# Two gated feed-forward layers around a state-space and pooling mixer

A Trainium2 kernel in raw Bass, and a series of changes to it. Each change is traced through the code, then its result is given.

The kernel runs five engines under hand-placed semaphores. The sync queue streams weight units into a ring of four `raw` slots, the Scalar engine makes a rounded copy `whi`, and the Vector engine makes the remainder `wlo`, so the Tensor engine can form three products per unit in PSUM. The opening transposes eight tiles of x through `PB[4]` to `PB[7]`, copies them to `xT`, and splits the gain-scaled tiles into `xghi` and `xglo`, while the first four weight units are converted by halves and accumulated in `PB[0]` to `PB[3]`. The later phases are the first feed-forward layer, the mixer, the second feed-forward layer and the final norm. Counting semaphores such as `x_ready`, `xg_hi`, `w_hi`, `w_lo` and `unit_done` order every hand-over between engines and every reuse of a slot or bank.

## The inputs

The reference program's inputs, by name, type and shape:

~~~text
x: float32 [1, 512, 1024]
ffn1_norm: float32 [1, 1024]
ffn1_w_gate: float32 [1, 1024, 2816]
ffn1_w_up: float32 [1, 1024, 2816]
ffn1_w_down: float32 [1, 2816, 1024]
mix_norm: float32 [1, 1024]
w_in: float32 [1, 1024, 3600]
conv_w: float32 [1, 4, 1536]
conv_b: float32 [1, 1536]
dt_bias: float32 [1, 16]
a_log: float32 [1, 16]
d_skip: float32 [1, 16]
ssd_norm: float32 [1, 1024]
pool_w: float32 [1, 4, 256, 256]
pool_scale: float32 [1, 1024]
w_out: float32 [1, 2048, 1024]
ffn2_norm: float32 [1, 1024]
ffn2_w_gate: float32 [1, 1024, 2816]
ffn2_w_up: float32 [1, 1024, 2816]
ffn2_w_down: float32 [1, 2816, 1024]
final_norm: float32 [1024]
~~~

## The kernel

This version passes the check below. Parts that the changes do not touch are left out, as marked.

~~~python
from contextlib import ExitStack
import numpy as np
import concourse.bass as bass
from concourse import mybir
F32 = mybir.dt.float32
F32R = mybir.dt.float32r
ALU = mybir.AluOpType
ACT = mybir.ActivationFunctionType
P = 128
S = 512
D = 1024
DK = D // P
DFF = 2816
FT = DFF // P
EPS = 1e-6
HEADS = 16
HD = D // HEADS
GROUPS = 2
HG = HEADS // GROUPS
LOW = 32
SPLIT = LOW + HEADS
STATE = 128
CH = 128
NC = S // CH
HALF = S // 2
TAPS = 4
CONV = D + 2 * GROUPS * STATE
CT = CONV // P
WINDOWS = (2, 4, 8, 16)
PG = D // len(WINDOWS)
PAD = 16
RING = 4
UB = 8
DOWN = (6, 6, 5, 5)
DOWN0 = (0, 6, 12, 17)
LAST_BANK, LAST_TOKENS, LAST_STAT = (5, 1), (7, 3), (0, 2)
N_GU = 2 * FT
N_DOWN = 4 * DK
M_FFN1 = 0
M_MIX = N_GU + N_DOWN
U_DT = 0
U_CONV = 1
U_Z = U_CONV + CT
U_U = U_Z + DK
U_POOL = U_U + DK
U_OUTP = U_POOL + 2
U_OUTS = U_OUTP + DK
M_FFN2 = M_MIX + U_OUTS + DK
N_UNITS = M_FFN2 + N_GU + N_DOWN
CONV_ORDER = (8, 9, 10, 11, 0, 1, 2, 3, 4, 5, 6, 7)
R_N1, R_MIX, R_N2, R_CW, R_CB = 0, 8, 16, 24, 24 + TAPS * CT
R_SSDN = R_CB + CT
R_PS = R_SSDN + DK
R_ALL = R_PS + DK
POOL_BANKS = (1, 0, 2, 3, 4, 5, 6, 7)
SCRATCH = ("dt", "b0", "b1", "acs", "col", "x0", "x1", "x2", "x3", "state00", "state01", "state02",
           "x4", "x5", "x6", "x7", "state10", "state11", "state12", "stat0", "stat1")
SC = {name: i for i, name in enumerate(SCRATCH)}
U_ORDER = (6, 7, 4, 5, 2, 3, 0, 1)
SPLIT_AT = (12, 14, 15)
def cols(tile):
    return slice(tile * S, (tile + 1) * S) if isinstance(tile, int) else bass.ds(tile * S, S)
def block(tile):
    return slice(tile * P, (tile + 1) * P) if isinstance(tile, int) else bass.ds(tile * P, P)
def one(i):
    return slice(i, i + 1) if isinstance(i, int) else bass.ds(i, 1)
def build(nc, t, out):
    with ExitStack() as ctx:
        def sb(name, shape, dt=F32):
            return ctx.enter_context(nc.sbuf_tensor(name, shape, dt))
        def sem(name):
            return ctx.enter_context(nc.semaphore(name))
# ... lines 73 to 75 left out
        xT = sb("xT", [P, DK * S])
        xghi = sb("xghi", [P, DK * S], F32R)
        xglo = sb("xglo", [P, DK * S], F32R)
        rstd = sb("rstd", [P, S])
        sq = sb("sq", [P, 2, S])
        sumsq = sb("sumsq", [P, S])
        ones = sb("ones", [P, P])
        ident = sb("ident", [P, P])
        causal = sb("causal", [P, P])
        par = sb("par", [P, R_ALL])
        eps = sb("eps", [P, 1])
        inv_count = sb("inv_count", [P, PAD])
        dt_bias = sb("dt_bias", [HEADS, 1])
        a_exp = sb("a_exp", [P, HEADS])
        skip_row = sb("skip_row", [P, HEADS])
        skip_col = sb("skip_col", [P, DK])
        tok_rms = sb("tok_rms", [P, 2, NC])
        base = (nc.sbuf_base + 63) // 64 * 64
        def at(name, offset, shape, dt=F32):
            return nc.alloc_sbuf_tensor_at(name, shape, dt, offset=base + offset)
        KB = 1024
        acthi = at("acthi", 0, [P, FT * S], F32R)
        actlo = at("actlo", 44 * KB, [P, FT * S], F32R)
        xload = at("xload", 0, [P, NC, D])
        prow = at("prow", 16 * KB, [P, P])
        in_diag = at("in_diag", 64 * KB, [P, S])
        in_sq_out = at("in_sq_out", 68 * KB, [P, NC, D])
        in_rms = tok_rms
        gate_buf = at("gate_buf", 88 * KB, [P, 2, D])
        gscaled = gate_buf[:, 0, :].rearrange("p (e s) -> p e s", e=2)
        gsilu = gate_buf[:, 1, :].rearrange("p (e s) -> p e s", e=2)
        gain_out = gate_buf[:, 0, :]
        act32 = at("act32", 96 * KB, [P, 2, S])
        xnew = act32
        xtok = at("xtok", 100 * KB, [P, NC, D])
        xdt = at("xdt", 0, [P, DK, NC, P])
        prev = at("prev", 16 * KB, [P, GROUPS, NC - 1, HG * HD])
        gm = at("gm", 28 * KB, [P, GROUPS, S])
        mixhi = at("mixhi", 0, [P, DK * S], F32R)
        mixlo = at("mixlo", 16 * KB, [P, DK * S], F32R)
        sp0 = [[at(f"sp0{n}{k}", (4 * i + 2 * k) * KB, [P, S], F32R) for k in range(2)] for i, n in enumerate("hl")]
        sp1 = [[at("sp1h0", 16 * KB, [P, S], F32R), at("sp1h1", 18 * KB, [P, S], F32R)],
               [at("sp1l0", 20 * KB, [P, S], F32R), at("sp1l1", 28 * KB, [P, S], F32R)]]
        xsT = at("xsT", 32 * KB, [P, DK * S])
        zT = at("zT", 48 * KB, [P, DK * S])
        sel32 = at("sel32", 48 * KB, [SPLIT, HEADS, P])
        pooled = at("pooled", 64 * KB, [P, DK * S])
        xst = at("xst", 64 * KB, [P, DK // 2, NC - 1, P])
        bT = at("bT", 70 * KB, [P, GROUPS, S])
        btok = at("btok", 74 * KB, [P, GROUPS, S])
        cT = at("cT", 80 * KB, [P, GROUPS, S])
        proj = at("proj", 84 * KB, [P, 2, PAD + S])
        conv = at("conv", 84 * KB + 4224, [P, 2, PAD + S])
# ... lines 129 to 145 left out
        PB = [ctx.enter_context(nc.psum_tensor(f"bank{i}", [P, S], F32)) for i in range(8)]
# ... lines 147 to 195 left out
        def slot(m):
            return m % RING
        def sums_before(p):
            return (DK + 1) * (p - 1) + 1
        def use(m, i):
            return (m // RING) * 16 + 16 + i * 16
        def half(h):
            return slice(h * HALF, (h + 1) * HALF)
        def doublings(i):
            return U_ORDER[i] // 2 + 1
        def pool_output(engine, q):
            if q % 4 == 3:
                engine.wait_ge(unit_done, M_MIX + U_POOL + q // 4 + 1)
            else:
                engine.wait_ge(pool_mm, q + 1 - (q + 1) // 4)
        blk = ctx.enter_context(nc.Block())
        @blk.sync
        def _(sp):
            def fetch(m, i, src, blocks=UB, width=P):
                sp.wait_ge(w_hi, i * RING + (m - RING + 1))
                sp.wait_ge(w_lo, i * RING + (m - RING + 1))
                dst = raw[:, slot(m), 0:blocks, :]
                if width != P:
                    dst = raw[:, slot(m), :, :].rearrange("p (g c) n -> p g (c n)", c=width // P)
                sp.dma_start(dst, src).then_inc(landed[slot(m)], 16)
            def ffn_fetch(f, m0):
                def gate_up(i):
                    for j in range(4):
                        w = (wg, wu)[j % 2][f]
                        c = i * (2 * P) + (j // 2) * P
                        c = slice(c, c + P) if isinstance(c, int) else bass.ds(c, P)
                        fetch(m0 + j, i, w[:, :, c])
                if f:
                    gate_up(0)
                with sp.Fori(1, FT // 2) as i:
                    gate_up(i)
                with sp.Fori(0, DK) as i:
                    for j in range(4):
                        fetch(m0 + N_GU + j, i, wd[f][:, DOWN0[j]:DOWN0[j] + DOWN[j], block(i)], DOWN[j])
            rows = ((t["ffn1_norm"], R_N1), (t["mix_norm"], R_MIX), (t["ffn2_norm"], R_N2),
                    (t["ssd_norm"], R_SSDN), (t["pool_scale"], R_PS), (t["conv_b"], R_CB))
            def row(a, r, landing):
                v = a[0].rearrange("(k p) -> k p", p=P)
                sp.dma_start(prow[r:r + v.shape[0], :], v).then_inc(landing, 16)
            row(*rows[0], norm_landed)
            for pair in (0, 2):
                for lo in (0, UB // 2):
                    ks = slice(lo, lo + UB // 2)
                    for m in (pair, pair + 1):
                        w = (wg, wu)[m % 2][0]
                        landing = half_landed[m] if lo == 0 else landed[m]
                        sp.dma_start(raw[:, m, ks, :], w[:, ks, block(m // 2)]).then_inc(landing, 16)
            for a, r in rows[1:]:
                row(a, r, par_landed)
            sp.dma_start(prow[R_CW:R_CW + TAPS * CT, :],
                         t["conv_w"][0].rearrange("w (k p) -> (w k) p", p=P)).then_inc(par_landed, 16)
            ffn_fetch(0, M_FFN1)
            sp.dma_start(dt_bias[:, :], t["dt_bias"][0].rearrange("(h a) -> h a", a=1)).then_inc(alog_landed, 16)
            sp.dma_start(a_exp[:, :], t["a_log"][0].partition_broadcast(P)).then_inc(alog_landed, 16)
            sp.dma_start(skip_row[:, :], t["d_skip"][0].partition_broadcast(P)).then_inc(alog_landed, 16)
            m = M_MIX
            fetch(m + U_DT, 0, w_in[:, :, T0:T0 + P])
            for i, tile in enumerate(CONV_ORDER):
                fetch(m + U_CONV + i, 0, w_in[:, :, C0 + tile * P:C0 + (tile + 1) * P])
            for i in range(DK):
                fetch(m + U_Z + i, 0, w_in[:, :, Z0 + i * P:Z0 + (i + 1) * P])
            for i, tile in enumerate(U_ORDER):
                fetch(m + U_U + i, 0, w_in[:, :, V0 + tile * P:V0 + (tile + 1) * P])
            for i in range(2):
                fetch(m + U_POOL + i, 0, pool_w[:, 4 - 4 * i:8 - 4 * i, :], width=PG)
            for i in range(DK):
                fetch(m + U_OUTP + i, 0, w_out[:, DK:2 * DK, block(i)])
            for i in range(DK):
                fetch(m + U_OUTS + i, 0, w_out[:, 0:DK, block(i)])
            ffn_fetch(1, M_FFN2)
            for c in range(NC):
                sp.wait_ge((out_even, out_odd)[c % 2], c // 2 + 1)
                sp.dma_start(out[0, block(c), :], xtok[:, c, :]).then_inc(out_landed, 16)
            sp.wait_ge(out_landed, 16 * NC)
        @blk.gpsimd
        def _(pool):
# ... lines 277 to 288 left out
            def sum_squares(p, adds=DK):
                pool.wait_ge(rstd_ready, p)
                pool.memset(sumsq[:, :], 0.0).then_inc(sum_own, 1)
                def add(d, e):
                    pool.wait_ge(sq_ready, d + (DK * (p - 1) + 1))
                    pool.wait_ge(sum_own, d + (sums_before(p) + 1))
                    pool.tensor_tensor(sumsq[:, :], sumsq[:, :], sq[:, e, :], ALU.add).then_inc(sum_own, 1)
                with pool.Fori(0, adds // 2) as i:
                    for e in range(2):
                        add(i * 2 + e, e)
                if adds % 2:
                    add(adds - 1, 0)
            def gates(f):
                with pool.Fori(0, FT // 2) as i:
                    for e in range(2):
                        pool.wait_ge(g_silu, i * 2 + (FT * f + e + 1))
                        pool.wait_ge(rstd_ready, 1 + 2 * f)
                        pool.tensor_tensor(gsilu[:, e, :], gsilu[:, e, :], rstd[:, :], ALU.mult).then_inc(g_r, 1)
# ... lines 307 to 319 left out
            def state_input(j):
                pool.wait_ge(scr_read, SC[f"x{j}"] + 1)
                pool.wait_ge(decay_ready, 1)
                if j >= DK // 2:
                    pool.wait_ge(scr_ready, SC["state02"] + 1)
                w = sm3("wst")[:, 0:NC - 1, 2 * j:2 * j + 2].unsqueeze(3).to_broadcast([P, NC - 1, 2, HD])
                pool.tensor_tensor(
                    xst[:, j % 4, :, :].rearrange("p c (e q) -> p c e q", e=2),
                    xdt[:, j, 0:NC - 1, :].rearrange("p c (e q) -> p c e q", e=2), w, ALU.mult).then_inc(xst_ready, 1)
# ... lines 329 to 372 left out
        def _(act):
            def convert(m, i=0):
                act.wait_ge(landed[slot(m)], use(m, i))
                if not (isinstance(i, int) and m + RING * i < RING):
                    act.wait_ge(unit_done, i * RING + (m - RING + 1))
                act.activation(whi[:, slot(m)], raw[:, slot(m)], ACT.Copy).then_inc(w_hi, 1)
            def norm_hi(p, d, gain):
                act.wait_ge(x_ready, d + (DK * p + 1))
                act.activation(xghi[:, cols(d)], xT[:, cols(d)], ACT.Copy,
                               scale=par[:, one(d + gain)]).then_inc(xg_hi, 1)
            def square(p, d, e, x):
                act.wait_ge(rstd_ready, p)
                act.wait_ge(x_ready, d + (DK * p + 1))
                act.wait_ge(sum_own, d + sums_before(p))
                act.activation(sq[:, e, :], x, ACT.Square).then_inc(sq_ready, 1)
            def rms(p):
                act.wait_ge(stat_ready, p + 1)
                act.activation(sq[:, 0, :], PB[6][:, :], ACT.Sqrt, bias=eps[:, 0:1], scale=1.0 / D).then_inc(std_ready, 1)
            def gate_up(f, m0, i, split=0):
                for j in range(4):
                    e, hidden = j // 2, i * 2 + (FT * f + j // 2)
                    if j % 2 == 0:
                        act.wait_ge(g_scaled, hidden + 1)
                        act.activation(gsilu[:, e, :], gscaled[:, e, :], ACT.Silu).then_inc(g_silu, 1)
                    else:
                        act.wait_ge(act_ready, hidden + 1)
                        act.activation(acthi[:, cols(i * 2 + e)], act32[:, e, :], ACT.Copy).then_inc(act_hi, 1)
                    if j >= split:
                        convert(m0 + j + RING, i)
            for i in range(DK // 2):
                two = slice(2 * i * P, 2 * (i + 1) * P)
                act.dma_start(xload[:, :, two],
                              t["x"][0, :, two].rearrange("(c p) f -> p c f", p=P)).then_inc(x_landed[i], 16)
            act.wait_ge(par_T, 1)
            act.activation(par[:, 0:DK], PB[7][:, 0:DK], ACT.Copy).then_inc(par_ready, 1)
            act.wait_ge(consts, 4)
            act.wait_ge(par_ready, 1)
            def first_hi_half(m, h):
                act.wait_ge((half_landed, landed)[h][m], 16)
                ks = slice(h * (UB // 2), (h + 1) * (UB // 2))
                act.activation(whi[:, m, ks], raw[:, m, ks], ACT.Copy).then_inc((first_hi, w_hi)[h], 1)
            def tile_hi(d):
                norm_hi(0, d, R_N1)
            for d in (0, 1):
                tile_hi(d)
            for m in (0, 1):
                first_hi_half(m, 0)
            for d in (2, 3):
                tile_hi(d)
            for m in (0, 1):
                first_hi_half(m, 1)
            for d in (4, 5, 6, 7):
                tile_hi(d)
            for m in (2, 3):
                for h in range(2):
                    first_hi_half(m, h)
            for c in range(NC):
                act.activation(in_sq_out[:, c, :], xload[:, c, :], ACT.Square,
                               accum_out=in_rms[:, 0, c:c + 1]).then_inc(in_sq, 1)
            act.wait_ge(in_sq, NC)
            act.activation(in_rms[:, 0, :], in_rms[:, 0, :], ACT.Sqrt, bias=eps[:, 0:1],
                           scale=1.0 / D).then_inc(std_ready, 1)
            act.wait_ge(par_T, 2)
            act.activation(par[:, DK:], PB[7][:, DK:R_ALL], ACT.Copy).then_inc(par_ready, 1)
            for m in (RING, RING + 1):
                convert(m)
            gate_up(0, M_FFN1, 0, split=2)
            with act.Fori(1, FT // 2) as i:
                gate_up(0, M_FFN1, i)
            with act.Fori(0, DK // 2) as i:
                for e in range(2):
                    for j in range(4):
                        if j == 3:
                            square(1, i * 2 + e, e, xT[:, cols(i * 2 + e)])
                            norm_hi(1, i * 2 + e, R_MIX)
                        convert(N_GU + 4 * e + j + RING, i * 2)
            M = M_MIX
            rms(1)
            convert(M + U_DT + RING)
            def silu(i):
                tile = CONV_ORDER[i]
                dst = (xsT[:, cols(tile)] if tile < DK else
                       bT[:, tile - DK, :] if tile < DK + GROUPS else cT[:, tile - DK - GROUPS, :])
                act.wait_ge(conv_sum, i + 1)
                act.activation(dst, conv[:, i % 2, PAD:], ACT.Silu).then_inc(silu_done, 1)
            def exps(h):
                act.wait_ge(d_ready, h + 1)
                act.activation(cbuf[:, h % 2, CH:], PB[4 + h % 2][:, CH:], ACT.Exp).then_inc(ea_ready, 1)
                act.activation(ebuf[:, h % 2, :], ebuf[:, h % 2, :], ACT.Exp).then_inc(e_ready, 1)
            for i, tile in enumerate(CONV_ORDER):
# ... lines 463 to 467 left out
                act.activation(conv[:, i % 2, PAD:], proj[:, i % 2, PAD:], ACT.Identity,
                               bias=par[:, R_CB + tile:R_CB + tile + 1],
                               scale=par[:, R_CW + 3 * CT + tile:R_CW + 3 * CT + tile + 1]).then_inc(conv_id, 1)
                act.activation(ebuf[:, i % 2, :], proj[:, i % 2, PAD - 3:PAD + S - 3], ACT.Copy,
                               scale=par[:, R_CW + tile:R_CW + tile + 1]).then_inc(tap_ready, 1)
                if i:
                    silu(i - 1)
                if m == 3:
                    act.wait_ge(alog_landed, 48)
                    act.activation(a_exp[:, :], a_exp[:, :], ACT.Exp).then_inc(aexp_ready, 1)
                    act.wait_ge(abs_ready, 1)
                    act.activation(sm("e"), sm("absv"), ACT.Exp, scale=-1.0).then_inc(exp_ready, 1)
                if m == 5:
                    act.wait_ge(sel_made, 1)
                    act.activation(sel[:, :, :], sel32[:, :, :], ACT.Copy).then_inc(sel_ready, 1)
                if m == 6:
                    act.wait_ge(scr_read, SC["acs"] + 1)
                    act.activation(acs_split[:, :], acsT[:, :], ACT.Copy).then_inc(acs_hi, 1)
                if m == 8:
                    act.wait_ge(decay_in, 1)
# ... lines 488 to 491 left out
            def split_hi(i):
                if i == 3:
                    pool_output(act, 1)
                elif i == 2:
                    act.wait_ge(a_bc, HEADS)
                else:
                    act.wait_ge(y_done, DK)
                for k in range(2):
                    act.wait_ge(pooled_ready, 2 * i + k + 1)
                    act.activation(splits[i][0][k][:, :], pooled[:, cols(U_ORDER[2 * i + k])], ACT.Copy).then_inc(sp_hi, 1)
            for h in range(HEADS):
                convert(M + U_Z + h + RING)
# ... lines 504 to 507 left out
            for g in range(4):
                for d in range(2):
                    q, tile = 2 * g + d, U_ORDER[2 * g + d]
                    pool_output(act, q)
                    act.activation(xghi[:, cols(tile)], PB[POOL_BANKS[q]][:, :], ACT.Copy,
                                   scale=par[:, R_PS + tile:R_PS + tile + 1]).then_inc(pool_hi, 1)
                if g == 0:
                    split_hi(3)
# ... lines 516 to 519 left out
            for j in range(DK):
                act.wait_ge(yg_ready, j + 1)
                if j >= 2:
                    act.wait_ge(ysum_own, 1 + j)
                act.activation(ebuf[:, j % 2, :], xsT[:, cols(j)], ACT.Square).then_inc(ysq_ready, 1)
                if j % 4 == 3:
                    convert(M + U_OUTP + j // 4 + RING)
            convert(M + U_OUTP + 2 + RING)
            convert(M + U_OUTP + 3 + RING)
            for g in range(GROUPS):
                n = SC[f"stat{g}"]
                act.wait_ge(scr_ready, n + 1)
                act.activation(cbuf[:, g, :], PB[2 + n % 2][:, :], ACT.Sqrt,
                               bias=eps[:, 0:1], scale=1.0 / (HG * HD)).then_inc(grms_ready, 1)
            for i in range(4):
                for j in (2 * i, 2 * i + 1):
                    act.wait_ge(yn_ready, j + 1)
                    act.activation(mixhi[:, cols(j)], xsT[:, cols(j)], ACT.Copy,
                                   scale=par[:, R_SSDN + j:R_SSDN + j + 1]).then_inc(mix_hi, 1)
                convert(M + U_OUTP + 4 + i + RING)
            with act.Fori(0, 2) as i:
# ... lines 541 to 550 left out
            def down(i, last=False):
                for e in range(1 if last else 2):
                    for j in range(4):
                        convert(M_FFN2 + N_GU + 4 * e + j + RING, i * 2)
                        if j == 3:
                            square(3, i * 2 + e, e, xnew[:, e, :])
# ... lines 557 to 560 left out
            for h in range(2):
                act.wait_ge(half_ready, h + 1)
                act.activation(sq[:, 1, half(h)], xnew[:, 1, half(h)], ACT.Square).then_inc(half_sq, 1)
                two = slice(2 * h, 2 * h + 2)
                act.wait_ge(tstat, h + 1)
                act.activation(tok_rms[:, 0, two], PB[LAST_STAT[h]][:, 0:2], ACT.Sqrt,
                               bias=eps[:, 0:1], scale=1.0 / D).then_inc(tstd, 1)
                act.wait_ge(trstd, h + 1)
                act.wait_ge(tok_read, DK + h)
                c = 2 * h + 1
                act.activation(xtok[:, c, :], xtok[:, c, :], ACT.Copy, scale=tok_rms[:, 1, c:c + 1]).then_inc(out_odd, 1)
        @blk.vector
        def _(dve):
            chain = [0]
            def link(ins):
                chain[0] += 1
                ins.then_inc(dve_own, 1)
                dve.wait_ge(dve_own, chain[0])
            def convert(m, i=0):
                dve.wait_ge(w_hi, i * RING + (m + 1))
                dve.tensor_tensor(wlo[:, slot(m)], raw[:, slot(m)], whi[:, slot(m)].bitcast(F32),
                                  ALU.subtract).then_inc(w_lo, 1)
            def norm_lo(p, d, gain):
                dve.wait_ge(xg_hi, d + (DK * p + 1))
                dve.scalar_tensor_tensor(out=xglo[:, cols(d)], in0=xT[:, cols(d)], scalar=par[:, one(d + gain)],
                                         in1=xghi[:, cols(d)].bitcast(F32), op0=ALU.mult,
                                         op1=ALU.subtract).then_inc(xg_lo, 1)
            def inverse(p):
                dve.wait_ge(std_ready, p + 1)
                dve.reciprocal(rstd[:, :], sq[:, 0, :]).then_inc(rstd_ready, 1)
                dve.wait_ge(rstd_ready, p + 1)
            def gate_up(f, m0, i, split=0):
                for j in range(4):
                    e, hidden = j // 2, i * 2 + (FT * f + j // 2)
                    dve.wait_ge(unit_done, i * RING + (m0 + j + 1))
                    if j % 2 == 0:
                        dve.tensor_tensor(gscaled[:, e, :], PB[j][:, :], rstd[:, :], ALU.mult).then_inc(g_scaled, 1)
                    else:
                        dve.wait_ge(g_r, hidden + 1)
                        dve.tensor_tensor(act32[:, e, :], PB[j][:, :], gsilu[:, e, :], ALU.mult).then_inc(act_ready, 1)
                        dve.wait_ge(act_hi, hidden + 1)
                        dve.tensor_tensor(actlo[:, cols(i * 2 + e)], act32[:, e, :],
                                          acthi[:, cols(i * 2 + e)].bitcast(F32), ALU.subtract).then_inc(act_lo, 1)
                    if j >= split:
                        convert(m0 + j + RING, i)
            def move(d):
                dve.wait_ge(x_in, d + 1)
                dve.tensor_copy(xT[:, cols(d)], PB[4 + d % 4][:, :]).then_inc(x_ready, 1)
            def first_lo_half(m, h):
                dve.wait_ge((first_hi, w_hi)[h], m + 1)
                ks = slice(h * (UB // 2), (h + 1) * (UB // 2))
                dve.tensor_tensor(wlo[:, m, ks], raw[:, m, ks], whi[:, m, ks].bitcast(F32),
                                  ALU.subtract).then_inc((first_lo, w_lo)[h], 1)
            for d in (0, 1):
                move(d)
            for d in (0, 1):
                norm_lo(0, d, R_N1)
            for m in (0, 1):
                first_lo_half(m, 0)
            for d in (2, 3):
                move(d)
            for d in (2, 3):
                norm_lo(0, d, R_N1)
            for m in (0, 1):
                first_lo_half(m, 1)
            for pair in ((4, 5), (6, 7)):
                for d in pair:
                    move(d)
                for d in pair:
                    norm_lo(0, d, R_N1)
            for m in (2, 3):
                for h in range(2):
                    first_lo_half(m, h)
            dve.wait_ge(std_ready, 1)
            dve.reciprocal(in_rms[:, 1, :], in_rms[:, 0, :]).then_inc(in_inv, 1)
            dve.wait_ge(in_inv, 1)
            for c in range(NC):
                dve.tensor_scalar(in_diag[:, block(c)], ident[:, :], in_rms[:, 1, c:c + 1], None,
                                  ALU.mult).then_inc(in_diags, 1)
            dve.wait_ge(stat_ready, 1)
            dve.tensor_copy(rstd[:, :], PB[6][:, :]).then_inc(rstd_ready, 1)
            dve.wait_ge(rstd_ready, 1)
            for m in (RING, RING + 1):
                convert(m)
            gate_up(0, M_FFN1, 0, split=2)
            with dve.Fori(1, FT // 2) as i:
                gate_up(0, M_FFN1, i)
            with dve.Fori(0, DK // 2) as i:
                for e in range(2):
                    for j in range(4):
                        d = i * 2 + e
                        if j == 3:
                            dve.wait_ge(unit_done, i * 8 + (N_GU + 4 * e + 4))
                            dve.scalar_tensor_tensor(out=xT[:, cols(d)], in0=PB[4 + e][:, :], scalar=0.5,
                                                     in1=xT[:, cols(d)], op0=ALU.mult, op1=ALU.add).then_inc(x_ready, 1)
                            norm_lo(1, d, R_MIX)
                        convert(N_GU + 4 * e + j + RING, i * 2)
            M = M_MIX
            def scratch(n):
                dve.wait_ge(scr_ready, n + 1)
                return PB[2 + n % 2]
            def project(q, dst):
                dve.wait_ge(unit_done, M + q + 1)
                rows = dst.shape[0]
                dve.tensor_tensor(dst, PB[q % 2][0:rows, :], rstd[0:rows, :], ALU.mult).then_inc(proj_read, 1)
# ... lines 666 to 687 left out
            def x_times_dt(j):
                w = sm3("dt")[:, :, 2 * j:2 * j + 2].unsqueeze(3).to_broadcast([P, NC, 2, HD])
                dve.tensor_tensor(xdt[:, j, :, :].rearrange("p c (e q) -> p c e q", e=2),
                                  scratch(SC[f"x{j}"])[:, :].rearrange("p (c e q) -> p c e q", c=NC, e=2),
                                  w, ALU.mult).then_inc(scr_read, 1)
# ... lines 693 to 705 left out
            def difference(h):
                dve.wait_ge(a_bc, h + 1)
                if h >= 2:
                    dve.wait_ge(y_done, h // 2 * 2)
                for c in range(NC):
                    exponent = dve.tensor_scalar(ebuf[:, h % 2, block(c)], PB[4 + h % 2][:, block(c)],
                                                 sm3("acs")[:, c, h:h + 1], 0.0, ALU.subtract, ALU.min)
                exponent.then_inc(d_ready, 1)
            def weigh(h):
                g = h // HG
                dve.wait_ge(e_ready, h + 1)
                dve.tensor_tensor(ebuf[:, h % 2, :], ebuf[:, h % 2, :], gm[:, g, :], ALU.mult).then_inc(m_ready, 1)
                dve.wait_ge(ea_ready, h + 1)
                dve.tensor_tensor(cbuf[:, h % 2, CH:], cbuf[:, h % 2, CH:], cT[:, g, CH:], ALU.mult).then_inc(ce_ready, 1)
            def skip(p):
                dve.wait_ge(y_done, 2 * p + 2)
                dve.scalar_tensor_tensor(out=xsT[:, cols(p)], in0=xsT[:, cols(p)],
                                         scalar=skip_col[:, p:p + 1], in1=PB[6 + p % 2][:, :],
                                         op0=ALU.mult, op1=ALU.add).then_inc(y_read, 1)
            def pool_mean(i):
                tile = U_ORDER[i]
                n = WINDOWS[tile // 2] - 1
                total = conv[:, (doublings(i) - 1) % 2, :]
                frame = proj[:, i % 2, :]
                dve.wait_ge(win_ready, i + 1)
                dve.scalar_tensor_tensor(out=pooled[:, tile * S + n:(tile + 1) * S], in0=total[:, PAD + n:],
                                         scalar=1.0 / (n + 1), in1=frame[:, PAD + n:], op0=ALU.mult, op1=ALU.subtract)
                head = pooled[:, tile * S:tile * S + n]
                link(dve.tensor_tensor(head, total[:, PAD:PAD + n], inv_count[:, 0:n], ALU.mult))
                dve.tensor_tensor(head, head, frame[:, PAD:PAD + n], ALU.subtract).then_inc(pooled_ready, 1)
            def split_lo(i):
                for k in range(2):
                    dve.wait_ge(sp_hi, 2 * i + k + 1)
                    dve.tensor_tensor(splits[i][1][k][:, :], pooled[:, cols(U_ORDER[2 * i + k])],
                                      splits[i][0][k][:, :].bitcast(F32), ALU.subtract).then_inc(sp_lo, 1)
# ... lines 741 to 873 left out
            with dve.Fori(0, 2) as i:
                for j in range(4):
                    d = i * 4 + j
                    dve.wait_ge(unit_done, d + (M + U_OUTS + 1))
                    dve.tensor_tensor(xT[:, cols(d)], PB[4 + j % 2][:, :], xT[:, cols(d)], ALU.add).then_inc(x_ready, 1)
                    norm_lo(2, d, R_N2)
                    convert(M + U_OUTS + j + RING, i)
# ... lines 881 to 884 left out
            def tokens(d, e):
                dve.wait_ge(tok_ready, d + 1)
                dve.tensor_tensor(xtok[:, :, block(d)], PB[6 + e][:, :].rearrange("p (c f) -> p c f", c=NC),
                                  gain_out[:, block(d)].unsqueeze(1).to_broadcast([P, NC, P]), ALU.mult).then_inc(tok_read, 1)
            def down(i, last=False):
                for e in range(1 if last else 2):
                    d = i * 2 + e
                    for j in range(4):
                        m = N_GU + 4 * e + j
                        if j == 1 and not (isinstance(i, int) and i == 0 and e == 0):
                            tokens(d - 1, 1 - e)
                        if j == 3:
                            dve.wait_ge(unit_done, i * 8 + (M_FFN2 + m + 1))
                            if not (isinstance(i, int) and i == 0):
                                dve.wait_ge(sq_ready, d + (2 * DK - 1))
                            dve.scalar_tensor_tensor(out=xnew[:, e, :], in0=PB[4 + e][:, :], scalar=0.5,
                                                     in1=xT[:, cols(d)], op0=ALU.mult, op1=ALU.add).then_inc(x_ready, 1)
                        convert(M_FFN2 + m + RING, i * 2)
            dve.wait_ge(gain_landed, 16)
# ... lines 904 to 910 left out
            for h in range(2):
# ... lines 912 to 917 left out
                dve.tensor_tensor(xtok[:, two, block(d)],
                                  PB[LAST_TOKENS[h]][:, 0:HALF].rearrange("p (c f) -> p c f", c=2),
                                  gain_out[:, block(d)].unsqueeze(1).to_broadcast([P, 2, P]), ALU.mult).then_inc(tok_read, 1)
                dve.wait_ge(tstd, h + 1)
                dve.reciprocal(tok_rms[:, 1, two], tok_rms[:, 0, two]).then_inc(trstd, 1)
# ... lines 923 to 927 left out
        def _(pe):
            def products(bank, m, i, blocks, hi, lo, k0, first=True, last=True, ready=None,
                         order=None, midway=None, width=P):
                pe.wait_ge(w_hi, i * RING + (m + 1))
# ... lines 932 to 944 left out
            def stat(p):
                pe.wait_ge(sum_own, sums_before(p) + DK + 1)
                pe.matmul(PB[6][:, :], ones[:, :], sumsq[:, :], start=True, stop=True).then_inc(stat_ready, 1)
            def gate_up(f, m0, i):
                first = isinstance(i, int)
                for j in range(4):
                    if not first:
                        pe.wait_ge((g_scaled, act_ready)[j % 2], i * 2 + (FT * f + j // 2 - 1))
                    products(PB[j][:, :], m0 + j, i, UB, xghi, xglo, 0,
                             ready=(xg_lo, DK * 2 * f) if first and j == 0 else None)
                    if first and j == 0:
                        stat(2 * f)
            def down(f, m0, i, behind=None, tiles=2):
                for e in range(tiles):
                    d = i * 2 + e
                    for j in range(4):
                        if j == 0:
                            if isinstance(i, int) and i == 0:
                                pe.wait_ge(x_ready, DK * (2 * f + 1))
                            else:
                                pe.wait_ge(x_ready, d + (DK * (2 * f + 1) - 1))
                        pe.wait_ge(act_lo, FT * f + DOWN0[j] + DOWN[j])
                        products(PB[4 + e][:, :], m0 + N_GU + 4 * e + j, i * 2, DOWN[j], acthi, actlo, DOWN0[j],
                                 first=j == 0, last=j == 3)
                        if j == 0 and behind and not (isinstance(i, int) and i == 0 and e == 0):
                            behind(d - 1, 1 - e)
            pe.wait_ge(consts, 4)
            pe.wait_ge(norm_landed, 16)
            pe.transpose(PB[7][:, 0:DK], prow[0:DK, :], ident[0:DK, 0:DK]).then_inc(par_T, 1)
            def x_tile(d):
                pe.wait_ge(x_landed[d // 2], 16)
                if d == 3:
                    pe.wait_ge(par_ready, 1)
                if d >= 4:
                    pe.wait_ge(x_ready, d - 3)
                for c in range(NC):
                    mm = pe.transpose(PB[4 + d % 4][:, block(c)], xload[:, c, block(d)], ident[:, :])
                mm.then_inc(x_in, 1)
            def part(m, *ks):
                bank = PB[m][:, :]
                h = ks[0] // (UB // 2)
                pe.wait_ge((first_hi, w_hi)[h], m + 1)
                for k in ks:
                    pe.wait_ge(xg_hi, k + 1)
                    pe.matmul(bank, whi[:, m, k, :], xghi[:, cols(k)], start=k == 0, stop=False)
                for k in ks:
                    pe.wait_ge(xg_lo, k + 1)
                    pe.matmul(bank, whi[:, m, k, :], xglo[:, cols(k)], start=False, stop=False)
                pe.wait_ge((first_lo, w_lo)[h], m + 1)
                for k in ks:
                    mm = pe.matmul(bank, wlo[:, m, k, :], xghi[:, cols(k)], start=False, stop=k == DK - 1)
                if ks[-1] == DK - 1:
                    mm.then_inc(unit_done, 1)
            for k in (0, 2, 4, 6):
                for d in (k, k + 1):
                    x_tile(d)
                for m in (0, 1):
                    part(m, k, k + 1)
            pe.wait_ge(par_landed, 16 * 6)
            pe.wait_ge(x_ready, DK)
            pe.transpose(PB[7][:, 0:R_ALL], prow[0:R_ALL, :], ident[0:R_ALL, 0:R_ALL]).then_inc(par_T, 1)
            part(2, 0, 1, 2, 3)
            part(2, 4, 5, 6, 7)
            pe.wait_ge(in_diags, NC)
            pe.matmul(PB[6][:, :], ones[:, :], in_diag[:, :], start=True, stop=True).then_inc(stat_ready, 1)
            part(3, 0, 1, 2, 3)
            part(3, 4, 5, 6, 7)
            with pe.Fori(1, FT // 2) as i:
                gate_up(0, M_FFN1, i)
            down(0, M_FFN1, 0)
            with pe.Fori(1, DK // 2) as i:
                down(0, M_FFN1, i)
            M = M_MIX
            def scratch(n):
                if n >= 2:
                    pe.wait_ge(scr_read, n - 1)
                return PB[2 + n % 2]
            def project(m, ready=None, midway=None):
                if m >= 2:
                    pe.wait_ge(proj_read, m - 1)
                products(PB[m % 2][:, :], M + m, 0, UB, xghi, xglo, 0, ready=ready, midway=midway)
            def chunks_to_tokens(bank, src, width=P, off=0, rows=P):
                for c in range(NC):
                    mm = pe.transpose(bank[:, off + c * width:off + (c + 1) * width], src[:, block(c)],
                                      ident[0:rows, 0:rows])
                return mm
            def x_to_tokens(j):
                pe.wait_ge(silu_done, 4 + j + 1)
                chunks_to_tokens(scratch(SC[f"x{j}"]), xsT[:, cols(j)]).then_inc(scr_ready, 1)
            def state_products(g, c):
                pe.wait_ge(xst_ready, 4 * (g + 1))
                pe.matmul(scratch(SC[f"state{g}{c}"])[:, :].rearrange("p (j f) -> p j f", j=4), btok[:, g, block(c)],
                          xst[:, :, c, :], start=True, stop=True).then_inc(scr_ready, 1)
            def decay_rows(h):
                if h < 2:
                    pe.wait_ge(gm_ready, h + 1)
                else:
                    pe.wait_ge(ea_ready, h - 1)
                pe.matmul(PB[4 + h % 2][:, :], sel[:, h, :], acs_split[:, :], start=True, stop=True).then_inc(a_bc, 1)
# ... lines 1044 to 1060 left out
            def first_states():
                state_products(0, 0)
                state_products(0, 1)
# ... lines 1064 to 1112 left out
            for g in range(4):
# ... lines 1114 to 1119 left out
                for d in range(2):
# ... lines 1121 to 1125 left out
                    for k in range(2):
# ... lines 1127 to 1129 left out
                        mm = pe.matmul(bank, wlo[:, slot(m), b, :], hi[k][:, :], start=False, stop=k == 1)
                    mm.then_inc(unit_done if q % 4 == 3 else pool_mm, 1)
            for d in range(DK):
                if d >= 2:
# ... lines 1134 to 1141 left out
            with pe.Fori(0, 2) as i:
                for j in range(4):
                    d = i * 4 + j
                    pe.wait_ge(x_ready, d + (2 * DK - 1))
                    products(PB[4 + j % 2][:, :], M + U_OUTS + j, i, UB, mixhi, mixlo, 0,
                             ready=(mix_lo, 0) if j == 0 else None)
# ... lines 1148 to 1150 left out
            def to_tokens(d, e):
                pe.wait_ge(x_ready, d + (3 * DK + 1))
                if not (isinstance(d, int) and d < 2):
                    pe.wait_ge(tok_read, d - 1)
                for c in range(NC):
                    mm = pe.transpose(PB[6 + e][:, block(c)], xnew[:, e, block(c)], ident[:, :])
                mm.then_inc(tok_ready, 1)
# ... lines 1158 to 1161 left out
            def finish(h):
# ... lines 1163 to 1172 left out
                mm.then_inc(tstat, 1)
            pe.wait_ge(x_ready, 4 * DK - 2)
            pe.wait_ge(tok_read, DK - 2)
            for h in range(2):
# ... lines 1177 to 1195 left out
_INS = ["x", "ffn1_norm", "ffn1_w_gate", "ffn1_w_up", "ffn1_w_down", "mix_norm", "w_in", "conv_w", "conv_b",
        "dt_bias", "a_log", "d_skip", "ssd_norm", "pool_w", "pool_scale", "w_out", "ffn2_norm",
        "ffn2_w_gate", "ffn2_w_up", "ffn2_w_down", "final_norm"]
def kernel(**inputs):
    import concourse.bacc as bacc
    from concourse.bass_utils import run_bass_kernel_spmd
    nc = bacc.Bacc("TRN2", target_bir_lowering=False, num_devices=1, dynamic_dma_scratch_size=1024)
    arrays, aps = {}, {}
    for name in _INS:
        a = np.ascontiguousarray(inputs[name])
        arrays["in_" + name] = a
        aps[name] = nc.dram_tensor("in_" + name, a.shape, mybir.dt.from_np(a.dtype), kind="ExternalInput").ap()
    out = nc.dram_tensor("out", (1, S, D), F32, kind="ExternalOutput").ap()
    build(nc, aps, out)
    return run_bass_kernel_spmd(nc, [arrays], core_ids=[0]).results[0]["out"]
~~~

## The check

Each version is built for the chip and then run in the instruction-level simulator with its race detector on. The run must end, and the outputs must be finite and agree with the reference within bounds. A version can fail by a data race (a PSUM bank conflict among them), a semaphore race, a deadlock, NaN or inf, wrong values, a read of memory that it has not written, or a refusal by the build. The simulator fills memory that was never written with NaN and refuses most reads of bytes that still belong to an earlier tile.

## Change 1, to the kernel above

~~~diff
--- before.py
+++ after.py
@@ -238,13 +238,12 @@
                 v = a[0].rearrange("(k p) -> k p", p=P)
                 sp.dma_start(prow[r:r + v.shape[0], :], v).then_inc(landing, 16)
             row(*rows[0], norm_landed)
-            for pair in (0, 2):
-                for lo in (0, UB // 2):
-                    ks = slice(lo, lo + UB // 2)
-                    for m in (pair, pair + 1):
-                        w = (wg, wu)[m % 2][0]
-                        landing = half_landed[m] if lo == 0 else landed[m]
-                        sp.dma_start(raw[:, m, ks, :], w[:, ks, block(m // 2)]).then_inc(landing, 16)
+            for lo in (0, UB // 2):
+                ks = slice(lo, lo + UB // 2)
+                for m in range(RING):
+                    w = (wg, wu)[m % 2][0]
+                    landing = half_landed[m] if lo == 0 else landed[m]
+                    sp.dma_start(raw[:, m, ks, :], w[:, ks, block(m // 2)]).then_inc(landing, 16)
             for a, r in rows[1:]:
                 row(a, r, par_landed)
             sp.dma_start(prow[R_CW:R_CW + TAPS * CT, :],
~~~

The change issues the first-half weight loads of all four raw slots before any second-half load, where each pair of slots was completed in turn. Two things are to be checked: whether half_landed[m] and landed[m] each still count exactly the half of raw slot m whose readers wait on them, and whether the eight loads still fill every half of every slot once from the right columns.

The new loops pair `lo` in (0, 4) with `m` in 0 to 3. `landing = half_landed[m] if lo == 0 else landed[m]` gives each of eight semaphores one load and so one +16. `first_hi_half` waits for 16 on `(half_landed, landed)[h][m]` and reads blocks 0-3 for h = 0 and 4-7 for h = 1, the blocks that load wrote. With one load per semaphore, 16 cannot be made up of parts of two. The Vector engine reads `raw` only behind `first_hi` or `w_hi`. The next increment of `landed[0]` is a `fetch` that waits for `w_hi` and `w_lo` at 1, and `convert(RING)` asks `use(4, 0)` = 32, which is 16 + 16.

The four slots times two halves make eight disjoint destinations, each named once. The source is `w[:, ks, block(m // 2)]` with `w = (wg, wu)[m % 2][0]`: slots 0 and 1 take gate and up columns 0-127, slots 2 and 3 columns 128-255. Neither expression depends on the loop order, and none of the eight loads waits on anything, so only arrival times move.

Verdict: it passes the check.

Result: the version passed the check.

## Change 2, on top of change 1

~~~diff
--- before.py
+++ after.py
@@ -99,7 +99,6 @@
         xload = at("xload", 0, [P, NC, D])
         prow = at("prow", 16 * KB, [P, P])
         in_diag = at("in_diag", 64 * KB, [P, S])
-        in_sq_out = at("in_sq_out", 68 * KB, [P, NC, D])
         in_rms = tok_rms
         gate_buf = at("gate_buf", 88 * KB, [P, 2, D])
         gscaled = gate_buf[:, 0, :].rearrange("p (e s) -> p e s", e=2)
@@ -411,22 +410,27 @@
                 ks = slice(h * (UB // 2), (h + 1) * (UB // 2))
                 act.activation(whi[:, m, ks], raw[:, m, ks], ACT.Copy).then_inc((first_hi, w_hi)[h], 1)
             def tile_hi(d):
-                norm_hi(0, d, R_N1)
-            for d in (0, 1):
-                tile_hi(d)
-            for m in (0, 1):
+                act.wait_ge(x_in, d + 1)
+                act.activation(xghi[:, cols(d)], PB[4 + d % 4][:, :], ACT.Copy,
+                               scale=par[:, one(d)]).then_inc(xg_hi, 1)
+            tile_hi(0)
+            first_hi_half(0, 0)
+            tile_hi(1)
+            for m in (1, 2):
                 first_hi_half(m, 0)
             for d in (2, 3):
                 tile_hi(d)
+            first_hi_half(3, 0)
+            for d in (4, 5):
+                tile_hi(d)
             for m in (0, 1):
                 first_hi_half(m, 1)
-            for d in (4, 5, 6, 7):
+            for d in (6, 7):
                 tile_hi(d)
             for m in (2, 3):
-                for h in range(2):
-                    first_hi_half(m, h)
+                first_hi_half(m, 1)
             for c in range(NC):
-                act.activation(in_sq_out[:, c, :], xload[:, c, :], ACT.Square,
+                act.activation(sq[:, :, :].rearrange("p e s -> p (e s)"), xload[:, c, :], ACT.Square,
                                accum_out=in_rms[:, 0, c:c + 1]).then_inc(in_sq, 1)
             act.wait_ge(in_sq, NC)
             act.activation(in_rms[:, 0, :], in_rms[:, 0, :], ACT.Sqrt, bias=eps[:, 0:1],
@@ -605,31 +609,29 @@
             def move(d):
                 dve.wait_ge(x_in, d + 1)
                 dve.tensor_copy(xT[:, cols(d)], PB[4 + d % 4][:, :]).then_inc(x_ready, 1)
+                dve.wait_ge(x_ready, d + 1)
+                norm_lo(0, d, R_N1)
             def first_lo_half(m, h):
                 dve.wait_ge((first_hi, w_hi)[h], m + 1)
                 ks = slice(h * (UB // 2), (h + 1) * (UB // 2))
                 dve.tensor_tensor(wlo[:, m, ks], raw[:, m, ks], whi[:, m, ks].bitcast(F32),
                                   ALU.subtract).then_inc((first_lo, w_lo)[h], 1)
-            for d in (0, 1):
-                move(d)
-            for d in (0, 1):
-                norm_lo(0, d, R_N1)
-            for m in (0, 1):
+            move(0)
+            first_lo_half(0, 0)
+            move(1)
+            for m in (1, 2):
                 first_lo_half(m, 0)
             for d in (2, 3):
                 move(d)
-            for d in (2, 3):
-                norm_lo(0, d, R_N1)
+            first_lo_half(3, 0)
+            for d in (4, 5):
+                move(d)
             for m in (0, 1):
                 first_lo_half(m, 1)
-            for pair in ((4, 5), (6, 7)):
-                for d in pair:
-                    move(d)
-                for d in pair:
-                    norm_lo(0, d, R_N1)
+            for d in (6, 7):
+                move(d)
             for m in (2, 3):
-                for h in range(2):
-                    first_lo_half(m, h)
+                first_lo_half(m, 1)
             dve.wait_ge(std_ready, 1)
             dve.reciprocal(in_rms[:, 1, :], in_rms[:, 0, :]).then_inc(in_inv, 1)
             dve.wait_ge(in_inv, 1)
@@ -976,6 +978,7 @@
                     pe.wait_ge(par_ready, 1)
                 if d >= 4:
                     pe.wait_ge(x_ready, d - 3)
+                    pe.wait_ge(xg_hi, d - 3)
                 for c in range(NC):
                     mm = pe.transpose(PB[4 + d % 4][:, block(c)], xload[:, c, block(d)], ident[:, :])
                 mm.then_inc(x_in, 1)
@@ -994,20 +997,32 @@
                     mm = pe.matmul(bank, wlo[:, m, k, :], xghi[:, cols(k)], start=False, stop=k == DK - 1)
                 if ks[-1] == DK - 1:
                     mm.then_inc(unit_done, 1)
-            for k in (0, 2, 4, 6):
-                for d in (k, k + 1):
-                    x_tile(d)
-                for m in (0, 1):
-                    part(m, k, k + 1)
+            for d in (0, 1):
+                x_tile(d)
+            for m in (0, 1):
+                part(m, 0, 1)
+            for d in (2, 3):
+                x_tile(d)
+            for m in (2, 3):
+                part(m, 0, 1)
+            for d in (4, 5):
+                x_tile(d)
+            for m in (0, 1):
+                part(m, 2, 3)
+            for d in (6, 7):
+                x_tile(d)
+            for m in (2, 3):
+                part(m, 2, 3)
+            part(0, 4, 5, 6, 7)
             pe.wait_ge(par_landed, 16 * 6)
             pe.wait_ge(x_ready, DK)
+            pe.wait_ge(xg_hi, DK)
             pe.transpose(PB[7][:, 0:R_ALL], prow[0:R_ALL, :], ident[0:R_ALL, 0:R_ALL]).then_inc(par_T, 1)
-            part(2, 0, 1, 2, 3)
-            part(2, 4, 5, 6, 7)
+            part(1, 4, 5, 6, 7)
             pe.wait_ge(in_diags, NC)
             pe.matmul(PB[6][:, :], ones[:, :], in_diag[:, :], start=True, stop=True).then_inc(stat_ready, 1)
-            part(3, 0, 1, 2, 3)
-            part(3, 4, 5, 6, 7)
+            for m in (2, 3):
+                part(m, 4, 5, 6, 7)
             with pe.Fori(1, FT // 2) as i:
                 gate_up(0, M_FFN1, i)
             down(0, M_FFN1, 0)
~~~

The change makes tile_hi read PSUM directly, folds norm_lo into move, interleaves the first four weight units, and sends the Square outputs to sq. Two things are to be checked: whether each PB[4 + d % 4] bank is rewritten only after both move and tile_hi have read it, and whether the four Square writes sharing sq are ordered against each other and every other user of sq.

Tiles d and d + 4 share the bank `PB[4 + d % 4]`. Its readers are now `move(d)`, which raises `x_ready`, and `tile_hi(d)`, which raises `xg_hi`. For d >= 4 the Tensor engine waits for both at d - 3, the counts of tile d - 4, and the parameter transpose into `PB[7]` waits for both at DK = 8. Every rewrite follows both reads.

The two reads are not ordered against each other. For d = 0, `act.wait_ge(x_in, d + 1)` and `dve.wait_ge(x_in, d + 1)` both ask for 1, raised by the last transpose of `x_tile(0)`. `tile_hi` no longer waits on `x_ready`, and the Vector wait on `xg_hi` sits in `norm_lo`, after the copy. Both engines may read all 128 partitions of `PB[4]` together. The Trainium skill's page "PSUM — Partial Sum Buffer" counts this as a collision, reads against reads included, with no arbitration.

At the second place, four Squares each write all 1024 floats of `sq` with no wait between them, a second fault. They are queued behind all eight `tile_hi` calls, so the collision at tile 0 is met first.

Verdict: it fails with a data race.

Result: the version failed with a data race.

~~~text
PsumBankConflict: PSUM bank conflict (core 0): Activation READ(bank4) and the earlier DVE READ(bank4) both use PSUM bank 4, partitions 0-31, and nothing orders them: the earlier instruction is DVE instruction #1 and engine Activation is only synchronized with DVE instructions through #0. Two engines may not access one 2048-byte PSUM bank within the same 32-partition quadrant at the same time, reads included and whether or not their bytes overlap (here partitions 0-127 on DVE and 0-127 on Activation): the bank is one single-ported RAM per partition and the hardware does not arbitrate. On trn2 the NEFF runs to completion and NRT reports TRAINIUM_NC_ERROR_TYPE_PSUM_COLLISION (NRT_EXEC_COMPLETED_WITH_ERR, code 1004), a colliding read can return corrupted data and a colliding Activation or DVE write is mostly dropped; measured for every pairing of a PE write, an Activation read or write and a DVE read or write in one block, clean across quadrants and across banks. Order the two with a semaphore wait, or put them on different banks. (neuron-cc's scheduler fences such pairs, in a pass concourse does not run; Tile serializes the accesses to each PSUM bank.)
[cut]
~~~

## Change 3, to the kernel above

~~~diff
--- before.py
+++ after.py
@@ -413,9 +413,10 @@
                 act.activation(whi[:, m, ks], raw[:, m, ks], ACT.Copy).then_inc((first_hi, w_hi)[h], 1)
             def tile_hi(d):
                 norm_hi(0, d, R_N1)
-            for d in (0, 1):
-                tile_hi(d)
-            for m in (0, 1):
+            tile_hi(0)
+            first_hi_half(0, 0)
+            tile_hi(1)
+            for m in (1, 2):
                 first_hi_half(m, 0)
             for d in (2, 3):
                 tile_hi(d)
~~~

The change reorders the scalar engine's opening, placing first_hi_half(0, 0) between the first two tile_hi calls and running first_hi_half(m, 0) for m in (1, 2) after them. Two things are to be checked: whether first_hi reaching m + 1 still means that the first half of whi slot m is written, and whether each half of whi is written once, before any first_lo_half or part reads it.

The Scalar queue now calls `first_hi_half(0, 0)`, `(1, 0)` and `(2, 0)` early. The untouched closing loop `for m in (2, 3):` with `for h in range(2):` then calls `(2, 0)` again, followed by `(2, 1)`, `(3, 0)` and `(3, 1)`. The `first_hi` increments therefore stand for slots 0, 1, 2, 2, 3. Count 3 is raised by slot 2, but count 4, which should mean slot 3, is raised by the second conversion of slot 2.

The first half of `whi` slot 2 is thus written twice, the second time behind `tile_hi(7)`. On the Vector queue `first_lo_half(2, 0)` waits for `first_hi` at 3, which the early write already gave. Its strongest other wait on the Scalar engine is `norm_lo(0, 7, R_N1)`, with `xg_hi` at 8, the instruction just before the second write. Nothing holds the read of `whi[:, 2, 0:4]` behind that write, so the read races it.

`first_lo_half(3, 0)`, let through at count 4 before slot 3 is converted, is a further fault. It stands two calls later on the Vector queue, so slot 2 is met first.

Verdict: it fails with a data race.

Result: the version failed with a data race.

~~~text
RaceCondition: Single-core race (core 0)
READ(w_hi_part) without proper synchronization with prior op WRITE(w_hi_part) which is Activation instruction #19, but this READ is only synchronized with Activation instructions through #18.
Prior Instruction I-794 : ACT Activation wait:S[half_landed2]>=16 out=[dt.float32r@w_hi_part_set+2048:[[4096, 128], [1, 512]]] in=[dt.float32@w_raw_set+2048:[[4096, 128], [1, 512]], 0, 1, 0] func=ActivationFunctionType.Copy  update:S[first_hi]++1
Current Instruction I-1692 : DVE TensorTensor wait:S[first_hi]>=3 out=[dt.float32r@w_lo_part_set+2048:[[4096, 128], [1, 512]]] in=[dt.float32@w_raw_set+2048:[[4096, 128], [1, 512]], dt.float32@w_hi_part_set+2048:[[4096, 128], [1, 512]]] op=AluOpType.subtract  update:S[first_lo]++1
~~~

## Change 4, on top of change 1

~~~diff
--- before.py
+++ after.py
@@ -412,19 +412,22 @@
                 act.activation(whi[:, m, ks], raw[:, m, ks], ACT.Copy).then_inc((first_hi, w_hi)[h], 1)
             def tile_hi(d):
                 norm_hi(0, d, R_N1)
-            for d in (0, 1):
-                tile_hi(d)
-            for m in (0, 1):
+            tile_hi(0)
+            first_hi_half(0, 0)
+            tile_hi(1)
+            for m in (1, 2):
                 first_hi_half(m, 0)
             for d in (2, 3):
                 tile_hi(d)
+            first_hi_half(3, 0)
+            for d in (4, 5):
+                tile_hi(d)
             for m in (0, 1):
                 first_hi_half(m, 1)
-            for d in (4, 5, 6, 7):
+            for d in (6, 7):
                 tile_hi(d)
             for m in (2, 3):
-                for h in range(2):
-                    first_hi_half(m, h)
+                first_hi_half(m, 1)
             for c in range(NC):
                 act.activation(in_sq_out[:, c, :], xload[:, c, :], ACT.Square,
                                accum_out=in_rms[:, 0, c:c + 1]).then_inc(in_sq, 1)
@@ -612,24 +615,24 @@
                                   ALU.subtract).then_inc((first_lo, w_lo)[h], 1)
             for d in (0, 1):
                 move(d)
+            first_lo_half(0, 0)
             for d in (0, 1):
                 norm_lo(0, d, R_N1)
-            for m in (0, 1):
+            first_lo_half(1, 0)
+            for d in (2, 3):
+                move(d)
+            for m in (2, 3):
                 first_lo_half(m, 0)
             for d in (2, 3):
+                norm_lo(0, d, R_N1)
+            for d in (4, 5, 6, 7):
                 move(d)
-            for d in (2, 3):
-                norm_lo(0, d, R_N1)
             for m in (0, 1):
                 first_lo_half(m, 1)
-            for pair in ((4, 5), (6, 7)):
-                for d in pair:
-                    move(d)
-                for d in pair:
-                    norm_lo(0, d, R_N1)
+            for d in (4, 5, 6, 7):
+                norm_lo(0, d, R_N1)
             for m in (2, 3):
-                for h in range(2):
-                    first_lo_half(m, h)
+                first_lo_half(m, 1)
             dve.wait_ge(std_ready, 1)
             dve.reciprocal(in_rms[:, 1, :], in_rms[:, 0, :]).then_inc(in_inv, 1)
             dve.wait_ge(in_inv, 1)
@@ -976,6 +979,7 @@
                     pe.wait_ge(par_ready, 1)
                 if d >= 4:
                     pe.wait_ge(x_ready, d - 3)
+                    pe.wait_ge(xg_hi, d - 3)
                 for c in range(NC):
                     mm = pe.transpose(PB[4 + d % 4][:, block(c)], xload[:, c, block(d)], ident[:, :])
                 mm.then_inc(x_in, 1)
@@ -994,20 +998,32 @@
                     mm = pe.matmul(bank, wlo[:, m, k, :], xghi[:, cols(k)], start=False, stop=k == DK - 1)
                 if ks[-1] == DK - 1:
                     mm.then_inc(unit_done, 1)
-            for k in (0, 2, 4, 6):
-                for d in (k, k + 1):
-                    x_tile(d)
-                for m in (0, 1):
-                    part(m, k, k + 1)
+            for d in (0, 1):
+                x_tile(d)
+            for m in (0, 1):
+                part(m, 0, 1)
+            for d in (2, 3):
+                x_tile(d)
+            for m in (2, 3):
+                part(m, 0, 1)
+            for d in (4, 5):
+                x_tile(d)
+            for m in (0, 1):
+                part(m, 2, 3)
+            for d in (6, 7):
+                x_tile(d)
+            for m in (2, 3):
+                part(m, 2, 3)
+            part(0, 4, 5, 6, 7)
             pe.wait_ge(par_landed, 16 * 6)
             pe.wait_ge(x_ready, DK)
+            pe.wait_ge(xg_hi, DK)
             pe.transpose(PB[7][:, 0:R_ALL], prow[0:R_ALL, :], ident[0:R_ALL, 0:R_ALL]).then_inc(par_T, 1)
-            part(2, 0, 1, 2, 3)
-            part(2, 4, 5, 6, 7)
+            part(1, 4, 5, 6, 7)
             pe.wait_ge(in_diags, NC)
             pe.matmul(PB[6][:, :], ones[:, :], in_diag[:, :], start=True, stop=True).then_inc(stat_ready, 1)
-            part(3, 0, 1, 2, 3)
-            part(3, 4, 5, 6, 7)
+            for m in (2, 3):
+                part(m, 4, 5, 6, 7)
             with pe.Fori(1, FT // 2) as i:
                 gate_up(0, M_FFN1, i)
             down(0, M_FFN1, 0)
~~~

The change interleaves the first four weight units by halves on three engines and adds xg_hi waits before PSUM banks are reused. Two things are to be checked: whether the new scalar, vector and tensor orders, with the xg_hi waits, contain no circular wait, and whether first_hi, w_hi, first_lo and w_lo still rise in slot order, so that reaching m + 1 covers slot m.

`x_tile(0)` and `x_tile(1)` feed moves 0 and 1. The Scalar queue then brings `first_hi` to 3 and `xg_hi` to 2, and the Vector queue brings `first_lo` and `xg_lo` to 2, which frees `part(0, 0, 1)` and `part(1, 0, 1)`. `x_tile(2)` and `x_tile(3)` feed moves 2 and 3, which release `first_hi_half(3, 0)`, `first_lo_half(2, 0)`, `(3, 0)` and `norm_lo` of tiles 2 and 3. Every remaining `part` on blocks 0 to 3 needs no more. `x_tile(4)` to `x_tile(7)` ask `x_ready` and `xg_hi` for 1 to 4, counts of tiles already moved. Moves 4 to 7 then feed `tile_hi`, and `pe.wait_ge(xg_hi, DK)` asks for the 8 that `part(0, 4, 5, 6, 7)` awaited. No wait looks ahead.

`first_hi` is raised for slots 0; 1, 2; 3, and `first_lo` for 0; 1; 2, 3. `w_hi` and `w_lo` rise for 0, 1; 2, 3. In this opening each has four ascending increments, all from one engine. The Trainium skill's page "TensorE: Matmul & The Clock Gate" states that ACT and DVE are strict FIFO, so m + 1 covers slot m.

Verdict: it passes the check.

Result: the version passed the check.

## Change 5, on top of change 4

~~~diff
--- before.py
+++ after.py
@@ -979,7 +979,6 @@
                     pe.wait_ge(par_ready, 1)
                 if d >= 4:
                     pe.wait_ge(x_ready, d - 3)
-                    pe.wait_ge(xg_hi, d - 3)
                 for c in range(NC):
                     mm = pe.transpose(PB[4 + d % 4][:, block(c)], xload[:, c, block(d)], ident[:, :])
                 mm.then_inc(x_in, 1)
@@ -1017,7 +1016,6 @@
             part(0, 4, 5, 6, 7)
             pe.wait_ge(par_landed, 16 * 6)
             pe.wait_ge(x_ready, DK)
-            pe.wait_ge(xg_hi, DK)
             pe.transpose(PB[7][:, 0:R_ALL], prow[0:R_ALL, :], ident[0:R_ALL, 0:R_ALL]).then_inc(par_T, 1)
             part(1, 4, 5, 6, 7)
             pe.wait_ge(in_diags, NC)
~~~

The change removes the two xg_hi waits on the tensor engine, one in x_tile and one before the second parameter transpose. Two things are to be checked: whether the x_ready wait in x_tile alone covers every reader of PB[4 + d % 4] before it is overwritten, and whether x_ready reaching DK alone covers every earlier reader of PB[7] before the parameter transpose writes it.

`x_tile(d)` writes `PB[4 + d % 4]`, and for d = 4 to 7 that bank last held tile d - 4. Its data is read by `move(d - 4)`. `tile_hi` calls `norm_hi`, whose input is `xT[:, cols(d)]` in SBUF, so `xg_hi` counts no reader of these banks. The Vector queue runs its moves in the order 0 to 7, each raising `x_ready` by 1, so `pe.wait_ge(x_ready, d - 3)` is met exactly when `move(d - 4)` has finished reading.

`PB[7]` has three earlier readers. The Scalar copy of `PB[7][:, 0:DK]` raises `par_ready`, which `x_tile(3)` awaits before it writes. `move(3)` raises `x_ready` to 4, which `x_tile(7)` awaits. `move(7)` raises it to 8 = DK, which the parameter transpose awaits. Each wait stands on the Tensor queue before the write that needs it.

The `xghi` operands keep their own guard: `part` still holds `pe.wait_ge(xg_hi, k + 1)`, and `part(0, 4, 5, 6, 7)` reaches 8 ahead of that transpose.

Verdict: it passes the check.

Result: the version passed the check.
